# Two modulated attention layers: stick-breaking and latent heads, then differential heads

A Trainium2 kernel in Tile, and a series of changes to it. Each change is traced through the code, then its result is given.

The kernel runs 1024 rows of width 1024 through a first layer of stick-breaking and latent attention heads and a second layer of differential heads, each with gates, an output product and a residual add. The dense and output products are made by `mm3`, which takes both operands already split into a high and a low part and accumulates three matmuls in a PSUM bank; ScalarE and VectorE evacuate the banks, GpSimd takes some splits and adds, and SyncE issues the loads and stores. Results that outlive their SBUF space, such as latents, scale rows and gates, are parked in DRAM tiles and loaded back later. Tiles of one tag share a fixed number of slots, and a slot passes on only when every access to its tile is done. Dependencies between recorded accesses order the engines, and `tc.issue_after` adds ordering edges on one engine's queue where the schedule needs them.

## The inputs

The reference program's inputs, by name, type and shape:

~~~text
x: float32 [1, 1024, 1024]
c: float32 [1, 1024]
pos_offset: int32 [1]
rel_bias_table: float32 [32, 8]
ada_w: float32 [2, 1024, 3072]
ada_b: float32 [2, 3072]
norm_g: float32 [2, 1024]
final_g: float32 [1024]
ab_w_in: float32 [1, 1024, 3232]
ab_q_norm_g: float32 [1, 384]
ab_kv_norm_g: float32 [1, 256]
ab_w_uq: float32 [1, 384, 768]
ab_w_ukv: float32 [1, 256, 1024]
ab_w_out: float32 [1, 1024, 1024]
dif_w_in: float32 [1, 1024, 4096]
dif_lam_q1: float32 [1, 64]
dif_lam_k1: float32 [1, 64]
dif_lam_q2: float32 [1, 64]
dif_lam_k2: float32 [1, 64]
dif_subln_g: float32 [1, 128]
dif_w_out: float32 [1, 1024, 1024]
~~~

## The kernel

This version passes the check below. Parts that the changes do not touch are left out, as marked.

~~~python
import math
from contextlib import ExitStack
import numpy as np
import concourse.bass as bass
import concourse.tile as tile
from concourse import mybir
from concourse.masks import make_identity
from concourse._compat import with_exitstack
F32 = mybir.dt.float32
F32R = mybir.dt.float32r
BF16 = mybir.dt.bfloat16
I32 = mybir.dt.int32
AF = mybir.ActivationFunctionType
ALU = mybir.AluOpType
AX = mybir.AxisListType
PSUM = bass.MemoryType.PSUM
DRAM = bass.MemoryType.DRAM
P = 128
D = 1024
S = 1024
KC = D // P
NT = S // P
NB_AB = 22
NEG = -1e30
ORDER = (4, 0, 5, 1, 6, 2, 7, 3)
ORDER_SEQ = (0, 1, 4, 2, 3, 5, 6, 7)
LAM_INIT = 0.8 - 0.6 * math.exp(-0.3)
NREL = 1152
NZB = 4
VB0 = 2
EH = "pool"
EL = "pool"
N_FILL = (3, 3, 2, 3, 2, 3, 4, 4)
QB1 = 3
N_AHEAD = ((0, "vs", 1), (1, "zt", 2), (2, "w_st", 2), (3, "w_st", 2))
SC = "aava"
WLO = ("vec", "vec", "vec", "pool", "pool")
PT1 = 3
MFT = (2, 3)
ZB1 = 2
INV_FREQ = (
# ... lines 42 to 46 left out
BUCKET_STARTS = (
# ... lines 48 to 52 left out
def _two_pi_parts():
    rest = 2.0 * math.pi
    parts = []
    for _ in range(3):
        m, e = math.frexp(rest)
        part = math.ldexp(math.floor(m * 1024.0) / 1024.0, e)
        parts.append(part)
        rest -= part
    parts.append(rest)
    return parts
@with_exitstack
def kernel_body(ctx, tc, a, out):
    nc = tc.nc
    mm = nc.tensor.matmul
    def dma(dst, src):
        dst = dst.bitcast(F32) if dst.dtype == F32R else dst
        src = src.bitcast(F32) if src.dtype == F32R else src
        return nc.sync.dma_start(dst, src)
    const = ctx.enter_context(tc.tile_pool(name="const", bufs=1))
    wpool = ctx.enter_context(tc.tile_pool(name="wpool", bufs=2))
    rpool = ctx.enter_context(tc.tile_pool(name="rpool", bufs=16))
    dram = ctx.enter_context(tc.tile_pool(name="dram", bufs=1, space=DRAM))
    ps_s = ctx.enter_context(tc.tile_pool(name="ps_s", bufs=3, space=PSUM))
    ps_t = ctx.enter_context(tc.tile_pool(name="ps_t", bufs=2, space=PSUM))
    ps_v = ctx.enter_context(tc.tile_pool(name="ps_v", bufs=1, space=PSUM))
    ps_d = ctx.enter_context(tc.tile_pool(name="ps_d", bufs=2, space=PSUM))
    def res(name, dt=F32R):
        return rpool.tile([P, S], dt, name=name, tag="res")
    def s_bank():
        return ps_s.tile([P, 512], F32, name="sc", tag="sc")
    def t_bank():
        return ps_t.tile([P, 512], F32, name="tr", tag="tr")
    def v_bank():
        return ps_v.tile([P, 512], F32, name="pv", tag="pv")
    def d_bank():
        return ps_d.tile([P, 512], F32, name="psd", tag="psd")
    zs_d = dram.tile([4, P, S], F32, name="zs_d")
    yh_d = [dram.tile([8, P, S], F32, name=f"yh{i}_d") for i in range(2)]
    yl_d = [dram.tile([8, P, S], F32, name=f"yl{i}_d") for i in range(2)]
    cqh_d = dram.tile([3, P, S], F32, name="cqh_d")
    cql_d = dram.tile([3, P, S], F32, name="cql_d")
    ckh_d = dram.tile([2, P, S], F32, name="ckh_d")
    ckl_d = dram.tile([2, P, S], F32, name="ckl_d")
    tq_d = dram.tile([2, P, S], F32, name="tq_d")
    rq_d = dram.tile([NT, P], F32, name="rq_d")
    rkv_d = dram.tile([NT, P], F32, name="rkv_d")
    krot_d = dram.tile([P, S], F32, name="krot_d")
    xp_d = dram.tile([S, D], F32, name="xp_d")
    x1_d = dram.tile([S, D], F32, name="x1_d")
    rel_r = dram.tile([8, NREL], F32, name="rel_r")
    rel_d = dram.tile([8, 24, NREL], F32, name="rel_d")
    rin_d = dram.tile([8, NT, P], F32, name="rin_d")
    rst_d = dram.tile([8, NT, P], F32, name="rst_d")
    gate_d = dram.tile([2, D], F32, name="gate_d")
    smalls = const.tile([P, 82], F32, name="smalls")
# ... lines 108 to 110 left out
    identf = const.tile([P, P], F32, name="identf")
    make_identity(nc, identf)
    identb = const.tile([P, P], BF16, name="identb")
    make_identity(nc, identb)
    ones_sq = const.tile([P, P], F32, name="ones_sq")
    nc.gpsimd.memset(ones_sq, 1.0)
    ones = ones_sq[:, 0:1]
    mask_sb = const.tile([P, P], BF16, name="mask_sb")
# ... lines 119 to 121 left out
    mask_ch = const.tile([P, P], BF16, name="mask_ch")
    nc.gpsimd.memset(mask_ch, 0.0)
    nc.gpsimd.memset(mask_ch[0:64, 64:128], NEG)
    modc = [const.tile([P, 16], F32, name=f"modc{i}") for i in range(2)]
    gsc = [const.tile([P, 8], F32, name=f"gsc{i}") for i in range(2)]
    c_act = const.tile([P, 8], F32, name="c_act")
    neglam = const.tile([P, 1], F32, name="neglam")
    subgl = const.tile([P, 1], F32, name="subgl")
    def sub(eng, out_, x_, y_):
        return (nc.vector if eng == "vec" else nc.gpsimd).tensor_tensor(out_, x_, y_, op=ALU.subtract)
    def split(hi, lo, src, eng_hi="act", eng_lo="vec"):
        if eng_hi == "act":
            nc.scalar.copy(hi, src)
        else:
            (nc.vector if eng_hi == "vec" else nc.gpsimd).tensor_copy(hi, src)
        return sub(eng_lo, lo, src, hi.bitcast(F32))
    def wprep(src, n=1024, eng_hi="act", eng_lo="pool", alloc=None):
        st = wpool.tile([P, 1024], F32, name="w_st", tag="w_st")
        dma(st[:, :n], src)
        alloc = alloc or (lambda name: wpool.tile([P, 1024], F32R, name=name, tag=name))
        hi, lo = alloc("w_hi"), alloc("w_lo")
        split(hi[:, :n], lo[:, :n], st[:, :n], eng_hi, eng_lo)
        return hi[:, :n], lo[:, :n]
    def mm3(ps, sh, sl, mh, ml, start, stop):
        mm(ps, sh, mh, start=start, stop=False)
        mm(ps, sh, ml, start=False, stop=False)
        mm(ps, sl, mh, start=False, stop=stop)
    def dense_fm(w, rhs, evac, bank=None):
        wh, wl = (t.rearrange("p (k c) -> p k c", c=P) for t in w)
        nk = len(rhs)
        for half in range(2):
            ps = (bank or d_bank)()
            sl = slice(half * 512, half * 512 + 512)
            for k in range(nk):
                mm3(ps, wh[:, k, :], wl[:, k, :], rhs[k][0][:, sl], rhs[k][1][:, sl], k == 0, k == nk - 1)
            evac(ps, half, sl)
    def rstd_cols(pool, ss, n, scale, eps, name, extra=None, bufs=2):
        h, r, t = (pool.tile([P, n], F32, name=name + x, tag=name + x, bufs=bufs) for x in "hrt")
        if extra is None:
            nc.vector.tensor_scalar(h, ss, scale, eps, op0=ALU.mult, op1=ALU.add)
        else:
            nc.vector.scalar_tensor_tensor(t, extra, eps, extra, op0=ALU.mult, op1=ALU.mult)
            nc.vector.scalar_tensor_tensor(h, ss, scale, t, op0=ALU.mult, op1=ALU.add)
        ri = r.bitcast(I32)
        nc.vector.tensor_scalar(ri, h.bitcast(I32), 1, None, op0=ALU.logical_shift_right)
        nc.vector.tensor_scalar(ri, ri, -1, 0x5F3759DF, op0=ALU.mult, op1=ALU.add)
        nc.vector.tensor_scalar(h, h, -0.5, None, op0=ALU.mult)
        for _ in range(3):
            nc.vector.tensor_mul(t, r, r)
            nc.vector.tensor_mul(t, t, h)
            nc.vector.scalar_tensor_tensor(r, t, 1.5, r, op0=ALU.add, op1=ALU.mult)
        return r
    def row_out(pool, cols, n, dst, bank):
        tr = bank()
        nc.tensor.transpose(tr[0:n, 0:P], cols, identf)
        row = pool.tile([16, P], F32, name="row", tag="row", bufs=2)
        nc.vector.tensor_copy(row[0:n], tr[0:n, 0:P])
        dma(dst, row[0:n])
    def row_bc(src, n):
        o = src.rearrange("(o t) p -> o (t p)", o=1)
        if src.shape[0] == NT:
            return o.to_broadcast([n, S])
        return o.rearrange("o (b x) -> o b x", b=2).to_broadcast([n, 2, 256])
    def cols_bc(dg, cols, bank):
        ps = bank()
        for n in range(4):
            sl = slice(n * P, n * P + P)
            nc.vector.tensor_scalar(dg[:, sl], identf, cols[:, n:n + 1], None, op0=ALU.mult)
            mm(ps[:, sl], ones_sq, dg[:, sl], start=True, stop=True)
        return ps
    def row_sums(tile_of, nt, bank):
        ps = bank()
        for t in range(nt):
            mm(ps[:, t:t + 1], tile_of(t), ones, start=True, stop=True)
        return ps[:, 0:nt]
    def modulate(pool, hT, layer, k, sl, src, eng_hi, eng_lo, tag="hf", bufs=3):
        hf = pool.tile([P, 512], F32, name="hf", tag=tag, bufs=bufs)
        nc.scalar.activation(hf, src, AF.Identity, scale=gsc[layer][:, k:k + 1], bias=modc[layer][:, k:k + 1])
        return split(hT[k][0][:, sl], hT[k][1][:, sl], hf, eng_hi, eng_lo)
    def mod_finish(layer):
        nc.vector.tensor_scalar(gsc[layer], modc[layer][:, 8:16], 1.0, None, op0=ALU.add)
        nc.vector.tensor_mul(gsc[layer], gsc[layer], ng[:, layer * 8:layer * 8 + 8])
    def z_evac(z, func, scale):
        def evac(ps, half, sl):
            nc.scalar.activation(z[:, sl], ps, func, scale=scale)
            if func == AF.Sigmoid:
                nc.vector.tensor_mul(z[:, sl], z[:, sl], ps)
            else:
                nc.vector.scalar_tensor_tensor(z[:, sl], z[:, sl], 1.0, ps, op0=ALU.add, op1=ALU.mult)
        return evac
    def v_evac(vs, scale=None):
        def evac(ps, half, sl):
            if scale is None:
                nc.scalar.copy(vs[:, sl], ps)
            else:
                nc.vector.tensor_mul(vs[:, sl], ps, scale[:, sl])
        return evac
    def v_rows(vs, hi, lo, n):
        for g in range(2):
            tr = t_bank()
            for j in range(4):
                nc.tensor.transpose(tr[:, j * P:(j + 1) * P], vs[:, (4 * g + j) * P:(4 * g + j + 1) * P], identf)
            src = tr.rearrange("p (t e d) -> p t e d", t=4, e=n)
            nc.scalar.copy(hi(g), src)
            sub("vec", lo(g), src, hi(g).bitcast(F32))
    def v_pair(vs, vt):
        v_rows(vs, lambda g: vt[:, 4 * g:4 * g + 4, 0::3, :], lambda g: vt[:, 4 * g:4 * g + 4, 1:3, :], 2)
    def pieces(i):
        L = P * (i + 1)
        if i < 4:
            return [(0, L, max(256, L))]
        return [(0, 512, 512), (512, L - 512, max(256, L - 512))]
    def scores(i, pairs, mask):
        q = slice(i * P, i * P + P)
        got = []
        for lo_, n, nn in pieces(i):
            ps = s_bank()
            diag = mask is not None and lo_ <= i * P < lo_ + n
            for m, (st, mv) in enumerate(pairs):
                mm(ps[:, :nn], st[:, q], mv[:, lo_:lo_ + nn], start=m == 0, stop=not diag and m == len(pairs) - 1)
            if diag:
                mm(ps[:, i * P - lo_:i * P - lo_ + P], identb, mask, start=False, stop=True)
            got.append((ps[:, :n], slice(lo_, lo_ + n)))
        return got
    def transpose_chunk(c, pa, pb):
        tiles = []
        for j in range(c + 1):
# ... lines 249 to 255 left out
            th = pools["pt"].tile([P, 512], F32R, name="pt_h", tag="pt_h")
            tl = pools["pt"].tile([P, 512], F32R, name="pt_l", tag="pt_l")
# ... lines 258 to 263 left out
    def pv_chunk(dst, tiles, passes):
        n = len(tiles)
        for j, tt in enumerate(tiles):
            for m in range(2):
                kb = 2 * j + 1 - m
                ps_ = passes(kb)
                for x, (st, w) in enumerate(ps_):
                    mm(dst, st, tt[w][:, m * 256:m * 256 + 256],
                       start=j == 0 and m == 0 and x == 0,
                       stop=j == n - 1 and m == 1 and x == len(ps_) - 1)
    def run_heads(weights_fn, passes, done, mid=None, seq=False):
        pt = {}
        pv = None
        order, mids, turns = (ORDER_SEQ, (4, 7), (2, 5, 6, 7)) if seq else (ORDER, (3, 7), (2, 3, 6, 7))
        for idx, i in enumerate(order):
# ... lines 279 to 281 left out
            if idx in turns:
# ... lines 283 to 285 left out
                if n % 2 == 0:
                    pv = v_bank()
                tiles = transpose_chunk(c, pt[2 * c], pt[2 * c + 1])
                pv_chunk(pv[:, b * 256:b * 256 + 256], tiles, passes)
                if n % 2 == 1:
                    done(pv, n // 2)
    def w_tile(i):
        if i < 4:
            return pools["pw"].tile([P, 512], F32, name="f0", tag="f0", bufs=2)
        return pools["pw"].tile([P, 1024], F32, name="g0", tag="g0", bufs=3)
    def u_tile(i):
        if i < 4:
            return pools["pu"].tile([P, 514], F32, name="f1", tag="f1", bufs=2)
        return pools["pu"].tile([P, 1026], F32, name="g1", tag="g1", bufs=2)
    def qk_dense(w, hT, b_t, bank=None):
        a_t = pools["qk"].tile([P, S], F32R, name="qk_a", tag="qk_a")
        k_t = pools["qk"].tile([P, S], F32R, name="qk_k", tag="qk_k")
        def evac(ps, half, sl):
            split(a_t[:, sl], k_t[:, sl], ps, "act", "vec")
        dense_fm(w, hT, evac, bank)
        dma(b_t[0:64], k_t[0:64])
        dma(k_t[0:64], a_t[64:128])
        dma(a_t[64:128], a_t[0:64])
        return a_t, b_t, k_t
    def zero_lo(n, pool):
        ts = [pool.tile([P, S], F32R, name=f"qk_b{j}", tag=f"qk_b{j}", bufs=1) for j in range(n)]
        for t_ in ts:
            nc.gpsimd.memset(t_[64:128].bitcast(F32), 0.0)
        return ts
    def half_passes(vt, e):
        st = lambda kb: vt[:, kb, 2 * e:2 * e + 2, :].rearrange("p s d -> p (s d)")
        return lambda kb: [(st(kb), 0), (st(kb), 1)]
    def par_view(ap, par, seq=False):
        if seq:
            return halves(ap[:, 512 * par:512 * par + 512])
        return ap.rearrange("p (b c x) -> p c b x", b=2, c=2)[:, par]
    def halves(ap):
        return ap.rearrange("p (b x) -> p b x", b=2)
    def col(i, seq=False):
        return i if seq else (i // 2) % 2 * 4 + i // 4 * 2 + i % 2
    def put_y(layer, blk, par, y, keep, pool, tag_h, tag_l, bufs):
        if keep is not None:
            split(halves(keep[par][0]), halves(keep[par][1]), y, "act", "vec")
            return
        yh = pool.tile([P, 512], F32R, name="yh", tag=tag_h, bufs=bufs)
        yl = pool.tile([P, 512], F32R, name="yl", tag=tag_l, bufs=bufs)
        split(halves(yh), halves(yl), y, "act", "pool")
        dma(par_view(yh_d[layer][blk], par), halves(yh))
        dma(par_view(yl_d[layer][blk], par), halves(yl))
    def keep_y():
        return [(pools["qk"].tile([P, S], F32R, name="y_h", tag="qk_a")[:, :512],
                 pools["qk"].tile([P, S], F32R, name="y_l", tag="qk_k")[:, :512]) for _ in range(2)]
    def finish_half(pool, pv, par, e, ot, seq=False):
        mine = slice(0, 64) if e == 0 else slice(64, 128)
        other = slice(64, 128) if e == 0 else slice(0, 64)
        cp = pool.tile([P, 512], F32, name="cp", tag="cp", bufs=1)
        nc.scalar.copy(cp[mine], pv[other])
        nc.vector.tensor_tensor(par_view(ot, par, seq)[mine], halves(pv)[mine], halves(cp)[mine], op=ALU.add)
    def load_wo(layer, half, f2s, alloc, gate, eng):
        wo = {}
        for f2 in f2s:
            st = wpool.tile([P, 1024], F32, name="w_st", tag="w_st")
# ... lines 348 to 357 left out
    def load_y(layer, t, f0, n, pool=None):
        yt = []
        for src, nm in ((yh_d[layer], "hi"), (yl_d[layer], "lo")):
            if pool is None:
                y_ = wpool.tile([P, 1024], F32R, name="w_" + nm, tag="w_" + nm)
            else:
                y_ = pool.tile([P, 4 * P], F32R, name="y_" + nm, tag="y_" + nm, bufs=2)
            y_ = y_.rearrange("p (f c) -> p f c", c=P)[:, :n, :]
            dma(y_, src[f0:f0 + n, :, t * P:t * P + P].rearrange("f p c -> p f c"))
            yt.append(y_)
        return {f0 + j: (yt[0][:, j, :], yt[1][:, j, :]) for j in range(n)}
    def rows_of(y2, t, f, seq=False):
        o = col(t, seq) % 4 * P
        return {f: tuple(y_[:, o:o + P] for y_ in y2[col(t, seq) // 4])}
    def cycle_bank():
        cyc[0] += 1
        return (s_bank, s_bank, s_bank, d_bank, d_bank)[cyc[0] % 5]()
    def out_half(ys, wo, fs, x_, xr, bank):
        ps = bank()
        for n, f in enumerate(fs):
            mm3(ps, ys[f][0], ys[f][1], wo[f][0], wo[f][1], n == 0, n == len(fs) - 1)
        nc.vector.tensor_tensor(x_, ps, xr, op=ALU.add)
    def load_gate(pool, layer, half, tag="gate", bufs=1):
        g = pool.tile([P, 512], F32, name="gate", tag=tag, bufs=bufs)
        dma(g, gate_d[layer:layer + 1, half * 512:half * 512 + 512].to_broadcast([P, 512]))
        return g
    pools = {}
    cyc = [0]
    FIN_BANK = (t_bank, s_bank)
    NLD = 6
    hT = [(res(f"h0h{k}"), res(f"h0l{k}")) for k in range(KC)]
    with tc.tile_pool(name="a0", bufs=1, reuse_waits="tile") as a0:
        sgc = a0.tile([P, 8], F32, name="sgc")
        nc.scalar.activation(sgc, c_sb, AF.Sigmoid)
        nc.vector.tensor_mul(c_act, c_sb, sgc)
        cb = a0.tile([P, D], F32, name="cb", tag="cs")
        dma(cb, a["c"].to_broadcast([P, D]))
        csg = a0.tile([P, D], F32, name="csg", tag="junkd")
        nc.scalar.activation(csg, cb, AF.Sigmoid)
        nc.vector.tensor_mul(cb, cb, csg)
        ada_st = {}
        def ada_load(k):
            ada_st[k] = a0.tile([P, 2, D], F32, name="ada_st", tag="ld", bufs=NLD)
            return dma(ada_st[k].rearrange("p i d -> p (i d)"), a["ada_t"][k - 1] if k else a["ada_0"])
        def wide(name, tag):
            return a0.tile([P, S], F32, name=name, tag=tag, bufs=4)
        def x_load(g):
            ts = []
            for t in range(4 * g, 4 * g + 4):
                xt = wide("xt", "ab"[g])
                dma(xt, a["x"][t * P:t * P + P, :])
                ts.append(xt)
            return ts
        def x_norm(xts):
            ss = a0.tile([P, 4], F32, name="ss", tag="ss", bufs=2)
            for j, xt in enumerate(xts):
                junk = a0.tile([P, D], F32, name="junk", tag="junk")
                nc.scalar.activation(junk, xt, AF.Square, accum_out=ss[:, j:j + 1])
            rs = rstd_cols(a0, ss, 4, 1.0 / D, 1e-6, "rc")
            for j, xt in enumerate(xts):
                if SC[j] == "a":
                    nc.scalar.activation(xt, xt, AF.Copy, scale=rs[:, j:j + 1])
                else:
                    last = nc.vector.tensor_scalar(xt, xt, rs[:, j:j + 1], None, op0=ALU.mult)
            return last
        def dots(st):
            m = a0.tile([P, 2], F32, name="adm", tag="adm", bufs=4)
            for n in range(2):
                junk = a0.tile([P, D], F32, name="junkd", tag="junkd")
                nc.vector.tensor_tensor_reduce(junk, st[:, n, :], cb, op0=ALU.mult, op1=ALU.add, scale=1.0, scalar=0.0,
                                               accum_out=m[:, n:n + 1])
            return m
        def ada_block(k):
            m = dots(ada_st[k]) if k else a0_ps
            nc.vector.tensor_tensor(modc[0][:, k::8], m, adab[:, k:16:8], op=ALU.add)
            return nc.vector.scalar_tensor_tensor(gsc[0][:, k:k + 1], modc[0][:, 8 + k:9 + k], 1.0, ng[:, k:k + 1],
                                                  op0=ALU.add, op1=ALU.mult)
        def x_mod(g, k, xts, lo):
            tr = t_bank()
            for j in range(4):
                nc.tensor.transpose(tr[:, j * P:(j + 1) * P], xts[j][:, k * P:(k + 1) * P], identf)
            hf = a0.tile([P, 512], F32, name="hf", tag="hf", bufs=3)
            sl = slice(g * 512, g * 512 + 512)
            nc.scalar.activation(hf, tr, AF.Identity, scale=gsc[0][:, k:k + 1], bias=modc[0][:, k:k + 1])
            hi = nc.scalar.copy(hT[k][0][:, sl], hf)
            return sub(lo, hT[k][1][:, sl], hf, hT[k][0][:, sl].bitcast(F32)), hi
        in_a0 = lambda tag, bufs: (lambda t_: (lambda name: t_[:, 0 if name == "w_hi" else 1, :]))(
            a0.tile([P, 2, 1024], F32R, name="wl", tag=tag, bufs=bufs))
        wl = []
        def w_load(b):
            alloc = (lambda name: wpool.tile([P, 1024], F32R, name=name, tag=name)) if b < 2 else \
                in_a0("acc", 1) if b == 2 else in_a0("ld", NLD)
            hi, lo = alloc("w_hi"), alloc("w_lo")
            st = wpool.tile([P, 1024], F32, name="w_st", tag="w_st") if b < 2 else wide("wst", "b")
            dma(st, a["w0"][16 + b])
            split(hi, lo, st, "act", WLO[b])
            wl.append(tuple(t_.rearrange("p (k c) -> p k c", c=P) for t_ in (hi, lo)))
        x0 = x_load(0)
        ada_load(0)
        a0_ps = v_bank()[:, 0:2]
        st0 = ada_st[0].rearrange("p i d -> p (i d)").rearrange("p (k i c) -> p k i c", i=2, c=P)
        for n in range(2):
            for k in range(KC):
                mm(a0_ps[:, n:n + 1], st0[:, k, n, :], c_act[:, k:k + 1], start=k == 0, stop=k == KC - 1)
        normed = x_norm(x0)
        with tc.issue_after(normed.ins):
            known = ada_block(0)
            x_mod(0, 0, x0, "vec")
            with tc.issue_after(known.ins):
                for b in (0, 1):
                    w_load(b)
# ... lines 469 to 473 left out
        loaded = ada_load(3)
        with tc.issue_after(loaded.ins):
            x1 = x_load(1)
        fb = [s_bank(), s_bank(), s_bank(), d_bank(), d_bank()]
        for k in range(KC):
            if k + 1 < KC:
                known = ada_block(k + 1)
                _, done = x_mod(0, k + 1, x0, "vec")
                if k + 4 < KC:
                    held = ada_load(k + 4)
            if k == 2:
                with tc.issue_after(known.ins), tc.issue_after(done.ins):
                    x_norm(x1)
            for b in range(5):
                mm3(fb[b], wl[b][0][:, k, :], wl[b][1][:, k, :], hT[k][0][:, :512], hT[k][1][:, :512], k == 0, k == KC - 1)
        sqt = {}
        def latent_evac(b, half, ps):
            sl = slice(half * 512, half * 512 + 512)
            if b % 2 == 0:
                sqt[half, b // 2] = wide("lsq", "ab"[half])
            gain, hi_d, lo_d, j = (qg, cqh_d, cql_d, b) if b < 3 else (kvg, ckh_d, ckl_d, b - 3)
            nc.scalar.activation(sqt[half, b // 2][:, b % 2 * 512:b % 2 * 512 + 512], ps, AF.Square)
            lh = a0.tile([P, 512], F32R, name="lat_h", tag="lat_h", bufs=2)
            ll = a0.tile([P, 512], F32R, name="lat_l", tag="lat_l", bufs=2)
            nc.scalar.activation(lh, ps, AF.Copy, scale=gain[:, j:j + 1])
            nc.vector.scalar_tensor_tensor(ll, ps, gain[:, j:j + 1], lh.bitcast(F32), op0=ALU.mult, op1=ALU.subtract)
            dma(hi_d[j][:, sl], lh)
            return dma(lo_d[j][:, sl], ll)
        for k in range(KC):
            ready, _ = x_mod(1, k, x1, "vec")
        for b in range(5):
            latent_evac(b, 0, fb[b])
        for b in range(5):
            ps = (s_bank, d_bank)[b % 2]()
            for k in range(KC):
                mm3(ps, wl[b][0][:, k, :], wl[b][1][:, k, :], hT[k][0][:, 512:], hT[k][1][:, 512:], k == 0, k == KC - 1)
            latent_evac(b, 1, ps)
        with tc.issue_after(ready.ins):
            pos_i = a0.tile([P, 1], I32, name="pos_i")
            dma(pos_i, a["pos"].to_broadcast([P, 1]))
            pos_f = a0.tile([P, 1], F32, name="pos_f")
            nc.vector.tensor_copy(pos_f, pos_i)
            ar = a0.tile([P, S], F32, name="ar", tag="ld", bufs=NLD)
            dma(ar, a["arange"].to_broadcast([P, S]))
            cs = a0.tile([P, S], F32, name="cs", tag="cs")
            nred = a0.tile([P, S], F32, name="nred", tag="junkd")
# ... lines 520 to 526 left out
            nc.vector.tensor_scalar(ar, ar, -3.1415925, None, op0=ALU.max)
            nc.scalar.activation(cs, ar, AF.Sin, scale=cst[:, 3:4])
            lamt = a0.tile([P, 4, 64], F32, name="lamt", tag="ld", bufs=NLD)
            dma(lamt.rearrange("p n d -> p (n d)"), a["lam"].to_broadcast([P, 256]))
            lj = a0.tile([P, 2, 64], F32, name="lj")
            nc.vector.tensor_mul(lj, lamt[:, 0::2, :], lamt[:, 1::2, :])
            le = a0.tile([P, 2], F32, name="le")
# ... lines 534 to 538 left out
        tab = a0.tile([32, 8], F32, name="tab")
        dma(tab, a["tab"])
        rows = a0.tile([8, NREL], F32, name="rows", tag="junk")
        for s3 in range(3):
            cl = slice(s3 * 384, s3 * 384 + 384)
            oh = a0.tile([32, 512], F32, name="oh", tag="hf", bufs=3)
            dma(oh[:, :384], a["onehot"][:, cl])
            ps = t_bank()
            mm(ps[0:8, :384], tab, oh[:, :384], start=True, stop=True)
            nc.scalar.mul(rows[:, cl], ps[0:8, :384], 8.0)
        dma(rel_r, rows)
        gt = a0.tile([P, 16], F32, name="gt")
        def ada_rest():
            bias = adab.rearrange("p (i n) -> p i n", n=8)
            for n in range(2):
                dst, b_ = ((gt, bias[:, 2::3, :]), (modc[1], bias[:, 3:5, :]))[n]
                dst = dst.rearrange("p (i n) -> p i n", n=8)
                for k in range(KC):
                    st = a0.tile([P, 2, D], F32, name="ada_st", tag="ld", bufs=NLD)
                    dma(st.rearrange("p i d -> p (i d)"), a["ada_r"][n, k])
                    nc.vector.tensor_tensor(dst[:, :, k], dots(st), b_[:, :, k], op=ALU.add)
                    yield k
        rest = ada_rest()
        def more(n):
            with tc.issue_after(ready.ins):
                for _ in range(n):
                    next(rest, None)
        def latent_norm(b0, n, row_d):
            part = lambda half, b: sqt[half, b // 2][:, b % 2 * 512:b % 2 * 512 + 512]
            for half in range(2):
                for b in range(b0 + 1, b0 + n):
                    nc.gpsimd.tensor_tensor(part(half, b0), part(half, b0), part(half, b), op=ALU.add)
            ss = row_sums(lambda t: part(t // 4, b0)[:, t % 4 * P:t % 4 * P + P], NT, v_bank)
            r = rstd_cols(a0, ss, NT, 1.0 / (n * P), 1e-6, "rl")
            row_out(a0, r, NT, row_d, v_bank)
        krt = wide("krt", "b")
        def kr_evac(ps, half, sl):
            nc.vector.tensor_mul(krt[:, sl], ps, cs[:, sl])
        latent_norm(0, 3, rq_d)
        latent_norm(3, 2, rkv_d)
        rqb = wide("rqb", "b")
        dma(rqb, row_bc(rq_d, P))
        more(3)
        te = wide("te", "a")
        nc.vector.tensor_copy(te[0:64], rqb[0:64])
        nc.vector.tensor_mul(te[64:128], rqb[64:128], cs[64:128])
        dma(tq_d[0], te)
        to = wide("to", "a")
        nc.vector.tensor_mul(to[0:64], rqb[0:64], cs[0:64])
        nc.vector.tensor_copy(to[64:128], rqb[64:128])
        dma(tq_d[1], to)
        with tc.issue_after(held.ins):
            wkr = wprep(a["w0"][21])
        dense_fm(wkr, hT, kr_evac, s_bank)
        more(2)
        krc = wide("krc", "b")
        for qd in range(4):
            o = qd ^ 1
            nc.scalar.copy(krc[32 * qd:32 * qd + 32], krt[32 * o:32 * o + 32])
        nc.gpsimd.tensor_tensor(krt, krt, krc, op=ALU.add)
        dma(krot_d, krt)
        more(2)
        for h in range(8):
            dma(rel_d[h], rel_r[h:h + 1, :].to_broadcast([24, NREL]))
        for b in range(NZB):
            z = wide("zb", "a")
            with tc.issue_after(held.ins):
                wz = wprep(a["w0"][8 + 4 + b])
            dense_fm(wz, hT, z_evac(z, AF.Sigmoid, 1.0), s_bank)
            dma(zs_d[b], z)
            more(4)
        more(16)
        row_out(a0, gt, 16, gate_d.rearrange("i (n p) -> (i n) p", p=P), t_bank)
        mod_finish(1)
    at0 = ExitStack()
    enter = lambda st, name, bufs, side="left": st.enter_context(
        tc.tile_pool(name=name, bufs=bufs, side=side, reuse_waits="tile"))
# ... lines 616 to 625 left out
    def v_tiles():
        vs = yp.tile([P, S], F32, name="vs", tag="vs", bufs=1)
        vt = yp.tile([P, NT, 4, 64], F32R, name="vt", tag="vt", bufs=VB0)
        return vs, vt
    qb = zero_lo(2, zp)
    for pr in range(4):
        ot = yp.tile([P, S], F32, name="ot", tag="ot", bufs=1)
        vs, vt = v_tiles()
        qk = [qk_dense(wprep(a["w0"][2 * pr]), hT, qb[0])]
        dense_fm(wprep(a["wv0"][pr]), hT, v_evac(vs))
        v_pair(vs, vt)
        zt = zp.tile([P, S], F32, name="zt", tag="zt")
        for e in range(2):
            a_t, b_t, k_t = qk[e]
            def sb_weights(i):
                L = P * (i + 1)
                u, w = u_tile(i), w_tile(i)
                nc.gpsimd.memset(u[:, L:L + 1], 1.0)
                for ps, sl in scores(i, [(a_t, k_t), (b_t, k_t)], mask_sb):
                    nc.scalar.activation(u[:, sl], ps, AF.Sigmoid, scale=-0.125)
                    nc.scalar.activation(w[:, sl], ps, AF.Sigmoid, scale=0.125)
                ur = u[:, 0:L][:, ::-1]
                nc.vector.tensor_tensor_scan(ur, ur, ur, 1.0, op0=ALU.mult, op1=ALU.bypass)
                nc.vector.tensor_mul(w[:, :L], w[:, :L], u[:, 1:L + 1])
                return w
            run_heads(sb_weights, half_passes(vt, e), lambda pv, par: finish_half(yp, pv, par, e, ot))
            if e == 0:
                qk.append(qk_dense(wprep(a["w0"][2 * pr + 1]), hT, qb[1]))
                dense_fm(wprep(a["w0"][8 + pr]), hT, z_evac(zt, AF.Sigmoid, 1.0))
        if pr < 4 - NZB:
            zm = zp.tile([P, S], F32, name="zt", tag="zt")
            dense_fm(wprep(a["w0"][12 + NZB + pr]), hT, z_evac(zm, AF.Sigmoid, 1.0))
            dma(zs_d[NZB + pr], zm)
        nc.gpsimd.tensor_mul(ot, ot, zt)
        for par in range(2):
# ... lines 661 to 671 left out
    rkv = mp.tile([P, S], F32, name="rkv", tag="rkv")
    dma(rkv, row_bc(rkv_d, P))
    for b in range(3):
        cq.append((res(f"cqh{b}"), res(f"cql{b}")))
# ... lines 676 to 678 left out
    for e in range(2):
        dma(tq[e], tq_d[e])
    kst = [(res(f"ksh{e}"), res(f"ksl{e}")) for e in range(2)]
    rr = (slice(64, 128), slice(0, 64))
    nr = (slice(0, 64), slice(64, 128))
    for half in range(2):
        sl = slice(half * 512, half * 512 + 512)
        kr_t = mp.tile([P, 512], F32, name="kr_t", tag="mq_f", bufs=2)
# ... lines 687 to 689 left out
    wo_alloc = lambda n: wop.tile([P, S], F32R, name=n, tag="wo")
    def rows_part(half, wo, fs, src):
        sl = slice(half * 512, half * 512 + 512)
        for t in range(NT):
            ys = load_y(0, t, fs[0], len(fs), mf)
            xr = mf.tile([P, 512], F32, name="xr", tag="xr", bufs=2)
            dma(xr, src[t * P:t * P + P, sl])
            out_half(ys, wo, fs, xr, xr, d_bank)
            dma(xp_d[t * P:t * P + P, sl], xr)
            yield
    def fill():
        for half in range(2):
            yield from rows_part(half, load_wo(0, half, (2, 3), wo_alloc, load_gate(mf, 0, half, "xr", 2), nc.gpsimd), (4, 5, 6, 7), a["x"])
        yield from rows_part(0, wo_a, (0, 1, 2), xp_d)
    filler = fill()
    y_last = None
    def mla_prep(h):
        pr, e = divmod(h, 2)
        qh_ = qkp.tile([P, S], F32R, name="mq_h", tag="qk_a")
        ql_ = qkp.tile([P, S], F32R, name="mq_l", tag="qk_k")
        def q_evac(ps, half, sl):
            qt = mp.tile([P, 512], F32, name="mq_f", tag="mq_f", bufs=2)
            nc.vector.tensor_mul(qt, ps, tq[e][:, sl])
            split(qh_[:, sl], ql_[:, sl], qt, "act", "pool")
        def kn_evac(ps, half, sl):
            knp = mp.tile([P, 512], F32, name="kn_f", tag="mq_f", bufs=2)
            nc.vector.tensor_mul(knp, ps, rkv[:, sl])
            for e_ in range(2):
                split(kst[e_][0][nr[e_], sl], kst[e_][1][nr[e_], sl], knp[nr[e_]], "act", "pool")
        if e == 0:
            pair["wq"] = wprep(a["wuq"][pr], 768, EH, EL)
        dense_fm([w[:, e * 384:e * 384 + 384] for w in pair["wq"]], cq, q_evac)
        if e == 0:
            pair["ot"] = yp.tile([P, S], F32, name="ot", tag="ot", bufs=1)
            vs, pair["vt"] = v_tiles()
            wkv = wprep(a["wukv"][pr], 512, EH, EL)
            dense_fm([w[:, 0:256] for w in wkv], ck, v_evac(vs, rkv))
            dense_fm([w[:, 256:512] for w in wkv], ck, kn_evac)
            v_pair(vs, pair["vt"])
            pair["zt"] = mf.tile([P, S], F32, name="zt", tag="zt", bufs=1)
            dma(pair["zt"], zs_d[pr])
        return qh_, ql_
    pair = {}
    prep = mla_prep(0)
    for h in range(8):
# ... lines 735 to 743 left out
        lst = mp.tile([P, NT], F32, name="lst", tag="lst", bufs=2)
        lst2 = mp.tile([P, 4], F32, name="lst2", tag="lst2", bufs=2)
        def mla_weights(i):
            w = w_tile(i)
            st = mp.tile([P, 3], F32, name="st", tag="st", bufs=4)
# ... lines 749 to 761 left out
        def mla_mid(par):
            c1 = slice(4 * par, 4 * par + 4)
            rl = mp.tile([P, 4], F32, name="rl", tag="rl", bufs=2)
# ... lines 765 to 767 left out
            elif par == 1:
                nc.vector.tensor_tensor(lst[:, 4:8], lst[:, 4:8], lst2, op=ALU.add)
            nc.vector.reciprocal(rl, lst[:, c1])
            row_out(mp, rl, 4, rin_d[h, c1], t_bank)
            rb = mp.tile([P, 512], F32, name="rb", tag="rb", bufs=1)
            dma(halves(rb)[nr[e]], row_bc(rin_d[h, c1], 64))
            z_ = par_view(zt, par, seq)
            nc.gpsimd.tensor_tensor(z_[nr[e]], halves(rb)[nr[e]], z_[nr[e]], op=ALU.mult)
        def mla_done(pv, par):
            finish_half(yp, pv, par, e, ot, seq)
            if e == 1:
                z_, o_ = par_view(zt, par, seq), par_view(ot, par, seq)
                nc.vector.tensor_tensor(o_, o_, z_, op=ALU.mult)
                put_y(0, pr, par, o_, y_last, yp, "yh", "yl", 1)
# ... lines 782 to 787 left out
    wo_b = load_wo(0, 1, (0, 1), wo_alloc, load_gate(mf, 0, 1, "xr", 2), nc.gpsimd)
    hT = [(res(f"h1h{k}"), res(f"h1l{k}")) for k in range(KC)]
    xs = {}
    ssq = [mp.tile([P, 4], F32, name=f"ss{g}") for g in range(2)]
    def e_load(t):
        ys = load_y(0, t, 0, 3, mf if t % 4 in MFT else None)
        ys.update(rows_of(y_last, t, 3, True))
        return ys
    def e_left(t, bank):
        sl = slice(0, 512)
        out_half(rows_of(y_last, t, 3, True), wo_a, (3,), xs[t][:, sl], xs[t][:, sl], bank)
    def e_right(t, ys, bank):
        sl = slice(512, 1024)
        out_half(ys, wo_b, (0, 1, 2, 3), xs[t][:, sl], xs[t][:, sl], bank)
    def e_square(t, junk):
        dma(x1_d[t * P:t * P + P, :], xs[t])
        nc.scalar.activation(junk, xs[t], AF.Square, accum_out=ssq[t // 4][:, t % 4:t % 4 + 1])
    def e_norm(pool, ts):
        g, j = divmod(ts[0], 4)
        n = len(ts)
        rs = rstd_cols(pool, ssq[g][:, j:j + n], n, 1.0 / D, 1e-6, f"rd{n}", bufs=1)
        for t in ts:
            r = rs[:, t - ts[0]:t - ts[0] + 1]
            if t % 2:
                nc.scalar.activation(xs[t], xs[t], AF.Copy, scale=r)
            else:
                nc.vector.tensor_scalar(xs[t], xs[t], r, None, op0=ALU.mult)
    def e_mod(g, ks, bank, *hf):
        for k in ks:
            tr = bank()
            for j in range(4):
                nc.tensor.transpose(tr[:, j * P:(j + 1) * P], xs[4 * g + j][:, k * P:(k + 1) * P], identf)
            modulate(hf[0], hT, 1, k, slice(g * 512, g * 512 + 512), tr, "vec", "pool" if k % 2 else "vec", *hf[1:])
    xs[0] = yp.tile([P, D], F32, name="x1_0", tag="vs", bufs=1)
    xv = yp.tile([P, 2, D], F32, name="x1_v", tag="vt", bufs=VB0)
    xs[1], xs[2] = xv[:, 0, :], xv[:, 1, :]
    xs[3] = mp.tile([P, D], F32, name="x1_3", tag="rkv")
    junk = wpool.tile([P, 1024], F32, name="junk", tag="w_st")
# ... lines 826 to 834 left out
    with tc.tile_pool(name="c0", bufs=1, reuse_waits="tile") as c0:
        junk = c0.tile([P, D], F32, name="junk")
        e_norm(c0, range(4))
        for t in range(4, 8):
            xs[t] = c0.tile([P, D], F32, name=f"x1_{t}")
            dma(xs[t], xp_d[t * P:t * P + P, :])
            e_right(t, ys[t], s_bank)
        for t in range(4, 8):
            e_left(t, s_bank)
            e_square(t, junk)
        e_mod(0, range(KC), d_bank, c0)
# ... lines 846 to 859 left out
    for h in range(8):
        bank = s_bank if h == 0 else d_bank
        comps = []
        for c in range(2):
            comps.append(qk_dense(wprep(a["w1"][2 * h + c]), hT, qb[nq % QB1], bank))
            nq += 1
            if c == 0:
                vs = yp.tile([P, S], F32, name="vs", tag="vs")
                dense_fm(wprep(a["wv1"][h]), hT, v_evac(vs), bank)
                zt = yp.tile([P, S], F32, name="zt", tag="zt", bufs=ZB1)
                dense_fm(wprep(a["w1"][16 + h]), hT, z_evac(zt, AF.Tanh, 0.5), bank)
        v_t = yp.tile([P, NT, 2, 128], F32R, name="v_t", tag="v_t")
        v_rows(vs, lambda g: v_t[:, 4 * g:4 * g + 4, 0:1, :], lambda g: v_t[:, 4 * g:4 * g + 4, 1:2, :], 1)
        tz = yp.tile([P, S], F32, name="tz", tag="tz")
# ... lines 874 to 876 left out
        lst = yp.tile([P, NT], F32, name="lst", tag="lst", bufs=2)
        lst2 = yp.tile([P, 4], F32, name="lst2", tag="lst2", bufs=2)
        fin = []
        seq = h == 7
        def diff_weights(i):
            L = P * (i + 1)
            c1 = col(i, seq)
            st = yp.tile([P, 10], F32, name="st", tag="st", bufs=4)
# ... lines 885 to 903 left out
        rb = yp.tile([P, S], F32, name="rb", tag="rb")
        if h == 7:
            y_last = keep_y()
        def diff_finish(pars):
            n, c0_ = 4 * len(pars), 4 * pars[0]
            bank = v_bank if h < 7 else FIN_BANK[pars[0]]
            ss = row_sums(lambda c: fin[pars[c // 4]][:, c % 4 * P:c % 4 * P + P], n, bank)
            r = rstd_cols(yp, ss, n, 1.0 / P, 1e-5, f"rf{n}", extra=lst[:, c0_:c0_ + n])
# ... lines 912 to 922 left out
        def diff_done(pv, par):
            ov = yp.tile([P, 512], F32, name="ov", tag="ov", bufs=2)
            nc.scalar.copy(ov, pv)
            sq = yp.tile([P, 512], F32, name="sq", tag="sq", bufs=2)
# ... lines 927 to 940 left out
    for pair_ in (N_AHEAD[0:2], N_AHEAD[2:4]):
        ys = {}
        for t, tag, bufs in pair_:
            ys[t] = load_y(1, t, 0, 6)
            ahead[t] = (wpool if tag == "w_st" else yp).tile([P, D], F32, name="xa", tag=tag, bufs=bufs)
# ... lines 946 to 951 left out
    with tc.tile_pool(name="e0", bufs=1, reuse_waits="tile") as e0:
        fg = e0.tile([P, D], F32, name="fg")
        dma(fg, a["final_g"].to_broadcast([P, D]))
        for t in range(NT):
            if t in ahead:
                xr, f0 = ahead[t], 6
            else:
                f0 = 0
                xr = e0.tile([P, D], F32, name="xr", tag="xr", bufs=4)
# ... lines 961 to 963 left out
            xn = e0.tile([P, D], F32, name="xn", tag="xn", bufs=3)
            ss = e0.tile([P, 2], F32, name="ss", tag="ss", bufs=2)
            junk = e0.tile([P, D], F32, name="junk", tag="junk", bufs=1)
# ... lines 967 to 970 left out
            s1 = e0.tile([P, 1], F32, name="s1", tag="s1", bufs=2)
# ... lines 972 to 980 left out
    def blk(w):
        k = w.shape[0] // P
        return w.reshape(k, P, w.shape[1]).transpose(1, 0, 2).reshape(P, -1)
    def wo_blk(w):
        return w.reshape(4, 2, P, 2, 512).transpose(3, 0, 2, 1, 4).reshape(2, 4, P, 1024)
    def cols(v):
        return v.reshape(-1, P).T
    def rows(w):
        return w.transpose(2, 3, 1, 0).reshape(8, P, 2 * D)
# ... lines 990 to 1043 left out
def kernel(**inputs):
# ... lines 1045 to 1049 left out
    for name, arr in arrays.items():
        aps[name] = nc.dram_tensor(f"in_{name}_dram", arr.shape, mybir.dt.from_np(arr.dtype), kind="ExternalInput").ap()
    out = nc.dram_tensor("out_0_dram", (S, D), F32, kind="ExternalOutput").ap()
# ... lines 1053 to 1057 left out
~~~

## The check

Each version is built for the chip and then run in the instruction-level simulator with its race detector on. The run must end, and the outputs must be finite and agree with the reference within bounds. A version can fail by a data race (a PSUM bank conflict among them), a semaphore race, a deadlock, NaN or inf, wrong values, a read of memory that it has not written, or a refusal by the build. The simulator fills memory that was never written with NaN and refuses most reads of bytes that still belong to an earlier tile. Tile gives a tile its slot at its first write; tiles of one tag take their slots in the order in which the code first writes them, while other ready work may be reordered; a deadlock over slots is found when the kernel is built.

## Change 1, to the kernel above

~~~diff
--- before.py
+++ after.py
@@ -145,7 +145,7 @@
     def mm3(ps, sh, sl, mh, ml, start, stop):
         mm(ps, sh, mh, start=start, stop=False)
         mm(ps, sh, ml, start=False, stop=False)
-        mm(ps, sl, mh, start=False, stop=stop)
+        return mm(ps, sl, mh, start=False, stop=stop)
     def dense_fm(w, rhs, evac, bank=None):
         wh, wl = (t.rearrange("p (k c) -> p k c", c=P) for t in w)
         nk = len(rhs)
@@ -560,7 +560,7 @@
                     yield k
         rest = ada_rest()
         def more(n):
-            with tc.issue_after(ready.ins):
+            with tc.issue_after(turned.ins):
                 for _ in range(n):
                     next(rest, None)
         def latent_norm(b0, n, row_d):
@@ -572,13 +572,17 @@
             r = rstd_cols(a0, ss, NT, 1.0 / (n * P), 1e-6, "rl")
             row_out(a0, r, NT, row_d, v_bank)
         krt = wide("krt", "b")
+        turned = None
         def kr_evac(ps, half, sl):
-            nc.vector.tensor_mul(krt[:, sl], ps, cs[:, sl])
+            nonlocal turned
+            turned = nc.vector.tensor_mul(krt[:, sl], ps, cs[:, sl])
+        with tc.issue_after(held.ins):
+            wkr = wprep(a["w0"][21])
+        dense_fm(wkr, hT, kr_evac, s_bank)
         latent_norm(0, 3, rq_d)
         latent_norm(3, 2, rkv_d)
         rqb = wide("rqb", "b")
         dma(rqb, row_bc(rq_d, P))
-        more(3)
         te = wide("te", "a")
         nc.vector.tensor_copy(te[0:64], rqb[0:64])
         nc.vector.tensor_mul(te[64:128], rqb[64:128], cs[64:128])
@@ -587,9 +591,6 @@
         nc.vector.tensor_mul(to[0:64], rqb[0:64], cs[0:64])
         nc.vector.tensor_copy(to[64:128], rqb[64:128])
         dma(tq_d[1], to)
-        with tc.issue_after(held.ins):
-            wkr = wprep(a["w0"][21])
-        dense_fm(wkr, hT, kr_evac, s_bank)
         more(2)
         krc = wide("krc", "b")
         for qd in range(4):
~~~

The change issues the wkr product and its kr_evac before both latent_norm calls, drops more(3), makes mm3 return its last matmul, and has more() queue behind turned instead of ready. Two things are to be checked: whether cs can take the "cs" slot from cb while the dots that read cb wait for turned, and whether krt, rqb and krc each get a "b" slot in their new order.

`cb` and `cs` share tag "cs" of pool `a0`, whose `bufs=1` gives one slot. `cs` is written by `nc.scalar.activation(cs, ar, AF.Sin, scale=cst[:, 3:4])` and can take the slot only when every reader of `cb` is done. Among those readers are the `dots` of `ada_rest`: 16 steps with two `tensor_tensor_reduce` each, 32 reads of `cb`, all traced inside `more()`. They run on VectorE, as does `turned`, the `tensor_mul` into `krt` that reads `cs`, so `tc.issue_after(turned.ins)` puts all 32 behind it.

On tag "b" the three `lsq` tiles of half 1 and `krt` make four, the number of slots. `rqb` and `krc` follow in slots that the `lsq` tiles free once both `latent_norm` calls have summed them, so the count is enough.

The first place closes a circle. `cs` waits for the slot of `cb`, `cb` waits for the 32 reads, the reads wait for `turned`, and `turned` waits for `cs`. Nothing in it can be scheduled, and the build stops.

Verdict: it deadlocks.

Result: the version deadlocked.

~~~text
DeadlockException: Deadlock detected!
Tile cs_815 (needed by I-827, InstActivation from kernel.py::528) is waiting for a slot of tag 'cs' (without tag= or offset=, a tile's tag is its name) of pool 'a0' (bufs=1); all of that tag's slots are held by cb_149.
Tile ada_st_1110 (needed by I-1111, InstDMACopy from kernel.py::70) is waiting for a slot of tag 'ld' of pool 'a0' (bufs=6); all of that tag's slots are held by ada_st_1001, ada_st_1016, ada_st_1024, ada_st_1102, ada_st_993, ar_813.
Tile ckh0_4541 (needed by I-4543, InstDMACopy from kernel.py::70) is waiting for a slot of tag 'res' of pool 'rpool' (bufs=16); all of that tag's slots are held by h0h0_127, h0h1_129, h0h2_131, h0h3_133, h0h4_135, h0h5_137, h0h6_139, h0h7_141, h0l0_128, h0l1_130, h0l2_132, h0l3_134, h0l4_136, h0l5_138, h0l6_140, h0l7_142.
[cut]
~~~

## Change 2, to the kernel above

~~~diff
--- before.py
+++ after.py
@@ -507,7 +507,7 @@
             ps = (s_bank, d_bank)[b % 2]()
             for k in range(KC):
                 mm3(ps, wl[b][0][:, k, :], wl[b][1][:, k, :], hT[k][0][:, 512:], hT[k][1][:, 512:], k == 0, k == KC - 1)
-            latent_evac(b, 1, ps)
+            behind = latent_evac(b, 1, ps)
         with tc.issue_after(ready.ins):
             pos_i = a0.tile([P, 1], I32, name="pos_i")
             dma(pos_i, a["pos"].to_broadcast([P, 1]))
@@ -587,9 +587,6 @@
         nc.vector.tensor_mul(to[0:64], rqb[0:64], cs[0:64])
         nc.vector.tensor_copy(to[64:128], rqb[64:128])
         dma(tq_d[1], to)
-        with tc.issue_after(held.ins):
-            wkr = wprep(a["w0"][21])
-        dense_fm(wkr, hT, kr_evac, s_bank)
         more(2)
         krc = wide("krc", "b")
         for qd in range(4):
~~~

The change names the last latent store of the second half behind, and removes the wprep of a["w0"][21] with the dense_fm that calls kr_evac. Two things are to be checked: whether the "b" tag still gives krt and krc slots in the order of their first writes, and whether every part of krt is written before the copies into krc and the add read it.

Tag "b" has four slots. After the tag's `xt` and `wst` tiles, the three `lsq` tiles of half 1 are written, then `rqb`. After that `krc` is written by the four `nc.scalar.copy` calls of the loop over `qd`, and `krt` only by `nc.gpsimd.tensor_tensor(krt, krt, krc, op=ALU.add)`. The `lsq` tiles are free once both `latent_norm` calls have read them, and `rqb` after its reads for `te` and `to`, so the tag has enough slots, but the first write of `krt` now stands behind that of `krc`.

`krt = wide("krt", "b")` writes nothing. The only lines that filled `krt` before its readers were the two calls of `kr_evac`, one per 512-column half, made by the removed `dense_fm`. `kr_evac` is still defined and nobody calls it. The copies read all 128 partitions of `krt` in blocks of 32, and those bytes lie in a "b" slot that earlier tiles filled, the `lsq` squares holding three of the four.

So the copies read bytes that still belong to an earlier tile, which the simulator refuses. A chip would send sums of such leftovers to `krot_d`. The name `behind` changes nothing.

Verdict: it reads memory that it has not written, or goes out of bounds.

Result: the version read memory that it had not written, or went out of bounds.

~~~text
RuntimeError: Attempt to read data for sbuf tensor krt_858 (id: 159) accessed memory that's potentially conflicting with
  - lsq_671 (line 403, id: 132)
~~~

## Change 3, to the kernel above

~~~diff
--- before.py
+++ after.py
@@ -507,7 +507,7 @@
             ps = (s_bank, d_bank)[b % 2]()
             for k in range(KC):
                 mm3(ps, wl[b][0][:, k, :], wl[b][1][:, k, :], hT[k][0][:, 512:], hT[k][1][:, 512:], k == 0, k == KC - 1)
-            latent_evac(b, 1, ps)
+            behind = latent_evac(b, 1, ps)
         with tc.issue_after(ready.ins):
             pos_i = a0.tile([P, 1], I32, name="pos_i")
             dma(pos_i, a["pos"].to_broadcast([P, 1]))
@@ -560,7 +560,7 @@
                     yield k
         rest = ada_rest()
         def more(n):
-            with tc.issue_after(ready.ins):
+            with tc.issue_after(turned.ins), tc.issue_after(behind.ins):
                 for _ in range(n):
                     next(rest, None)
         def latent_norm(b0, n, row_d):
@@ -572,13 +572,17 @@
             r = rstd_cols(a0, ss, NT, 1.0 / (n * P), 1e-6, "rl")
             row_out(a0, r, NT, row_d, v_bank)
         krt = wide("krt", "b")
+        turned = None
         def kr_evac(ps, half, sl):
-            nc.vector.tensor_mul(krt[:, sl], ps, cs[:, sl])
+            nonlocal turned
+            turned = nc.vector.tensor_mul(krt[:, sl], ps, cs[:, sl])
+        with tc.issue_after(held.ins):
+            wkr = wprep(a["w0"][21])
+        dense_fm(wkr, hT, kr_evac, s_bank)
         latent_norm(0, 3, rq_d)
         latent_norm(3, 2, rkv_d)
         rqb = wide("rqb", "b")
         dma(rqb, row_bc(rq_d, P))
-        more(3)
         te = wide("te", "a")
         nc.vector.tensor_copy(te[0:64], rqb[0:64])
         nc.vector.tensor_mul(te[64:128], rqb[64:128], cs[64:128])
@@ -587,9 +591,6 @@
         nc.vector.tensor_mul(to[0:64], rqb[0:64], cs[0:64])
         nc.vector.tensor_copy(to[64:128], rqb[64:128])
         dma(tq_d[1], to)
-        with tc.issue_after(held.ins):
-            wkr = wprep(a["w0"][21])
-        dense_fm(wkr, hT, kr_evac, s_bank)
         more(2)
         krc = wide("krc", "b")
         for qd in range(4):
~~~

The change issues the wkr product before both latent_norm calls, drops more(3), and makes more() queue behind turned and behind, the last latent store. Two things are to be checked: whether the ada_st DMAs held behind that store leave it nothing of theirs to wait for, and whether cb, read by those dots, can free the "cs" slot for cs, which turned reads.

`behind` is `dma(lo_d[j][:, sl], ll)` for `b` = 4 of half 1. It needs `ll`, which needs the bank `ps` after 24 matmuls on `wl[4]` and `hT`. `hT` rests on `ada_block(0)` to `ada_block(7)`, whose data come from `ada_load`, not from `more()`; `wl[4]` sits in an "ld" slot taken ahead of every `ada_rest` tile. The store thus waits for none of the 16 loads in `more()`, and they only follow it on the SyncE queue. This edge points one way.

Tag "cs" has one slot, held by `cb`. Each of the 16 steps of `ada_rest` calls `dots`, which reads `cb` twice on VectorE. `turned` is a VectorE multiply too, so all 32 reads are queued behind it. `turned` reads `cs`, which the `AF.Sin` activation fills, and that write needs the slot.

The slot comes free only when all 32 reads are done. The activation waits for them, they wait for `turned`, and `turned` waits for the activation. The circle cannot be scheduled, and the build fails.

Verdict: it deadlocks.

Result: the version deadlocked.

~~~text
DeadlockException: Deadlock detected!
Tile cs_815 (needed by I-827, InstActivation from kernel.py::528) is waiting for a slot of tag 'cs' (without tag= or offset=, a tile's tag is its name) of pool 'a0' (bufs=1); all of that tag's slots are held by cb_149.
Tile ckh0_4541 (needed by I-4543, InstDMACopy from kernel.py::70) is waiting for a slot of tag 'res' of pool 'rpool' (bufs=16); all of that tag's slots are held by h0h0_127, h0h1_129, h0h2_131, h0h3_133, h0h4_135, h0h5_137, h0h6_139, h0h7_141, h0l0_128, h0l1_130, h0l2_132, h0l3_134, h0l4_136, h0l5_138, h0l6_140, h0l7_142.
Tile ada_st_1110 (needed by I-1111, InstDMACopy from kernel.py::70) is waiting for a slot of tag 'ld' of pool 'a0' (bufs=6); all of that tag's slots are held by ada_st_1001, ada_st_1016, ada_st_1024, ada_st_1102, ada_st_993, ar_813.
[cut]
~~~

## Change 4, to the kernel above

~~~diff
--- before.py
+++ after.py
@@ -574,23 +574,16 @@
         krt = wide("krt", "b")
         def kr_evac(ps, half, sl):
             nc.vector.tensor_mul(krt[:, sl], ps, cs[:, sl])
-        latent_norm(0, 3, rq_d)
-        latent_norm(3, 2, rkv_d)
-        rqb = wide("rqb", "b")
-        dma(rqb, row_bc(rq_d, P))
-        more(3)
-        te = wide("te", "a")
-        nc.vector.tensor_copy(te[0:64], rqb[0:64])
-        nc.vector.tensor_mul(te[64:128], rqb[64:128], cs[64:128])
-        dma(tq_d[0], te)
-        to = wide("to", "a")
-        nc.vector.tensor_mul(to[0:64], rqb[0:64], cs[0:64])
-        nc.vector.tensor_copy(to[64:128], rqb[64:128])
-        dma(tq_d[1], to)
+        def z_block(b):
+            z = wide("zb", "a")
+            with tc.issue_after(held.ins):
+                wz = wprep(a["w0"][8 + 4 + b])
+            last = dense_fm(wz, hT, z_evac(z, AF.Sigmoid, 1.0), s_bank)
+            dma(zs_d[b], z)
+            return last
         with tc.issue_after(held.ins):
             wkr = wprep(a["w0"][21])
-        dense_fm(wkr, hT, kr_evac, s_bank)
-        more(2)
+        last = dense_fm(wkr, hT, kr_evac, s_bank)
         krc = wide("krc", "b")
         for qd in range(4):
             o = qd ^ 1
~~~

The change removes both latent_norm calls, the rqb, te and to work and two more() calls, defines z_block without calling it, and keeps dense_fm's result in last. Two things are to be checked: whether the remaining more() calls finish ada_rest before row_out reads gt and mod_finish reads modc[1], and whether tq_d and rkv_d are written before the loads into tq and rkv.

`ada_rest` yields 16 times: eight steps fill `gt`, eight fill columns of `modc[1]`. The calls that remain are `more(2)` after the store to `krot_d`, `more(4)` in each of the `NZB` = 4 trips, and `more(16)`. Two plus 16 already exceeds 16, so the generator ends in the last trip, and the rest get `None`. All writes of `gt` and `modc[1]` are traced before `row_out` and `mod_finish(1)`, so this place holds. `z_block` is never called, and `last` is never read.

`rkv_d` was written only by `row_out` inside `latent_norm(3, 2, rkv_d)`, and `tq_d` only by the stores of `te` and `to`. All of these are gone. Their readers remain: `dma(rkv, row_bc(rkv_d, P))` and, a few lines further on, `dma(tq[e], tq_d[e])`. Neither has a writer to wait for.

The load of `rkv` comes first in the code. It spreads 1024 values that were never written over 128 partitions, and in the simulator every one is NaN. A chip would scale the latent values by stale HBM bytes.

Verdict: it produces NaN or inf.

Result: the version produced NaN or inf.

~~~text
NonfiniteError: rkv_d_89 has 131072 nan elements, 100%
~~~
